# A change to a kernel

A Trainium2 kernel in raw Bass for eight cores. Each change is traced through the code before it is run; then its result is given, and at the end why.

## The inputs

From the reference program:

~~~python
D_MODEL = 1024
BATCH = 8
SEQ = 2048
DEPTH = 2
N_A_LAYERS = DEPTH // 2
N_B_LAYERS = DEPTH - N_A_LAYERS
D_FF = 2816
LRU_WIDTH = D_MODEL
LRU_BLOCKS = 4
LRU_BLOCK_WIDTH = LRU_WIDTH // LRU_BLOCKS
CONV_WIDTH = 4
RG_C = 8.0
N_HEADS = 8
QK_DIM = 64
V_DIM = 2 * QK_DIM
KV_WIDTH = N_HEADS * (2 * QK_DIM + V_DIM)
ROPE_THETA = 10000.0
Q_BLOCK = 128
EPS = 1e-6
kernel_name = "yoco_hawk_diffattn_macaron"
def setup_inputs(seed: int = 0) -> dict:
    key = jax.random.key(seed)
    ks = jax.random.split(key, 32)
    f32 = jnp.float32
    nrm = lambda k, shape, fan_in: jax.random.normal(k, shape, f32) * (fan_in ** -0.5)
    gain = lambda k, shape: 1.0 + 0.02 * jax.random.normal(k, shape, f32)
    small = lambda k, shape: 0.01 * jax.random.normal(k, shape, f32)
    R = LRU_WIDTH
    u = jax.random.uniform(ks[14], (N_A_LAYERS, R), f32, 0.9, 0.999)
    a0 = u ** (1.0 / RG_C)
    rg_lambda = jnp.log(a0) - jnp.log1p(-a0)
    return {
        "x": jax.random.normal(ks[0], (BATCH, SEQ, D_MODEL), f32),
        "ffn1_norm": gain(ks[1], (DEPTH, D_MODEL)),
        "ffn1_w_in": nrm(ks[2], (DEPTH, D_MODEL, 2 * D_FF), D_MODEL),
        "ffn1_w_out": nrm(ks[3], (DEPTH, D_FF, D_MODEL), D_FF),
        "mix_norm": gain(ks[4], (DEPTH, D_MODEL)),
        "ffn2_norm": gain(ks[5], (DEPTH, D_MODEL)),
        "ffn2_w_in": nrm(ks[6], (DEPTH, D_MODEL, 2 * D_FF), D_MODEL),
        "ffn2_w_out": nrm(ks[7], (DEPTH, D_FF, D_MODEL), D_FF),
        "rg_w_in": nrm(ks[8], (N_A_LAYERS, D_MODEL, 2 * R), D_MODEL),
        "rg_b_in": small(ks[9], (N_A_LAYERS, 2 * R)),
        "rg_conv_w": nrm(ks[10], (N_A_LAYERS, CONV_WIDTH, R), CONV_WIDTH),
        "rg_conv_b": small(ks[11], (N_A_LAYERS, R)),
        "rg_gate_w": nrm(ks[12], (N_A_LAYERS, LRU_BLOCKS, LRU_BLOCK_WIDTH, 2 * LRU_BLOCK_WIDTH), LRU_BLOCK_WIDTH),
        "rg_gate_b": small(ks[13], (N_A_LAYERS, LRU_BLOCKS, 2 * LRU_BLOCK_WIDTH)),
        "rg_lambda": rg_lambda,
        "rg_w_out": nrm(ks[15], (N_A_LAYERS, R, D_MODEL), R),
        "rg_b_out": small(ks[16], (N_A_LAYERS, D_MODEL)),
        "kv_norm": gain(ks[17], (D_MODEL,)),
        "w_kv": nrm(ks[18], (D_MODEL, KV_WIDTH), D_MODEL),
        "diff_w_q": nrm(ks[19], (N_B_LAYERS, D_MODEL, N_HEADS * 2 * QK_DIM), D_MODEL),
        "diff_lambda": 0.1 * jax.random.normal(ks[20], (N_B_LAYERS, 4, QK_DIM), f32),
        "diff_subln": gain(ks[21], (N_B_LAYERS, V_DIM)),
        "diff_w_o": nrm(ks[22], (N_B_LAYERS, N_HEADS * V_DIM, D_MODEL), N_HEADS * V_DIM),
        "final_norm": gain(ks[23], (D_MODEL,)),
    }
~~~

## The kernel

This version passes the check below. Parts that the changes do not touch are left out, as marked.

~~~python
import math
from contextlib import ExitStack
import numpy as np
import ml_dtypes
import concourse.bass as bass
import concourse.mybir as mybir
from concourse.bass_utils import run_bass_kernel_spmd
F32 = mybir.dt.float32
BF16 = mybir.dt.bfloat16
AF = mybir.ActivationFunctionType
ALU = mybir.AluOpType
T = 2048
D = 1024
KD = 8
FF = 2816
NFF = 22
NB = 512
NTB = 4
EPS = 1e-6
GRAN = 64
LAMBDA_INIT = 0.8 - 0.6 * math.exp(-0.3 * 1)
ALL_STAGES = ("ffn1_0", "rg", "ffn2_0", "ffn1_1", "attn", "ffn2_1")
CV = {}
# ... lines 24 to 30 left out
NCV = _c
DV = {}
# ... lines 33 to 38 left out
NDV = _c
class Arena:
    def __init__(self, name, nbytes):
        n = (nbytes + GRAN - 1) // GRAN + 1
        self.name = name
        self.last_w = [None] * n
        self.readers = [None] * n
class Ref:
    __slots__ = ("ap", "rngs")
    def __init__(self, ap, rngs):
        self.ap = ap
        self.rngs = rngs
# ... lines 51 to 102 left out
class Prog:
    ENGS = ("pe", "act", "dve", "pool", "sp")
    def __init__(self):
        self.ops = {e: [] for e in self.ENGS}
        self.dma_count = {}
        self.seq = 0
    def add(self, eng, fn, reads=(), writes=(), dma=None, n_dma=1):
        op = Op()
        op.eng = eng
        op.fn = fn
        op.inc = False
        op.semval = None
        op.dma_sem = dma
        op.dma_val = None
        self.seq += 1
        op.seq = self.seq
        deps = {}
        def add_dep(o):
            if o is None:
                return
            if o.dma_sem is not None:
                key = ("dma", id(o))
            else:
                if o.eng == eng and eng == "pe":
                    return
                key = o.eng
            cur = deps.get(key)
            if cur is None or o.seq > cur.seq:
                deps[key] = o
        for r in reads:
            for (ar, lo, hi) in r.rngs:
                for g in range(lo // GRAN, (hi - 1) // GRAN + 1):
                    add_dep(ar.last_w[g])
        for w in writes:
            for (ar, lo, hi) in w.rngs:
                for g in range(lo // GRAN, (hi - 1) // GRAN + 1):
                    add_dep(ar.last_w[g])
                    rd = ar.readers[g]
                    if rd:
                        for o in rd.values():
                            add_dep(o)
        rkey = eng if dma is None else ("dma", id(op))
        for r in reads:
            for (ar, lo, hi) in r.rngs:
                for g in range(lo // GRAN, (hi - 1) // GRAN + 1):
                    rd = ar.readers[g]
                    if rd is None:
                        rd = ar.readers[g] = {}
                    rd[rkey] = op
        for w in writes:
            for (ar, lo, hi) in w.rngs:
                for g in range(lo // GRAN, (hi - 1) // GRAN + 1):
                    ar.last_w[g] = op
                    ar.readers[g] = None
        op.deps = list(deps.values())
        if dma is not None:
            c = self.dma_count.get(dma, 0) + n_dma
            self.dma_count[dma] = c
            op.dma_val = 16 * c
        self.ops[eng].append(op)
        return op
    def emit(self, nc):
        for e in self.ENGS:
            for op in self.ops[e]:
                for d in op.deps:
                    if d.dma_sem is None:
                        d.inc = True
        for e in self.ENGS:
            c = 0
            for op in self.ops[e]:
                if op.inc and op.dma_sem is None:
                    c += 1
                    op.semval = c
        with ExitStack() as es:
            sems = {}
            for e in ("pe", "act", "dve", "pool"):
                sems[e] = es.enter_context(nc.semaphore("s_" + e))
            for name in self.dma_count:
                sems[name] = es.enter_context(nc.semaphore("d_" + name))
            block = es.enter_context(nc.Block())
            def run(e, engobj):
                known = {}
                for op in self.ops[e]:
                    need = {}
                    for d in op.deps:
                        if d.dma_sem is not None:
                            key, v = d.dma_sem, d.dma_val
                        else:
                            key, v = d.eng, d.semval
                        if known.get(key, 0) >= v:
                            continue
                        if need.get(key, 0) < v:
                            need[key] = v
                    for key, v in need.items():
                        engobj.wait_ge(sems[key], v)
                        known[key] = v
                    if op.fn is not None:
                        ins = op.fn(engobj)
                        if op.dma_sem is not None:
                            for one in (ins if isinstance(ins, list) else [ins]):
                                one.then_inc(sems[op.dma_sem], 16)
                        elif op.inc:
                            ins.then_inc(sems[e], 1)
            @block.tensor
            def _(eng):
                run("pe", eng)
            @block.scalar
            def _(eng):
                run("act", eng)
            @block.vector
            def _(eng):
                run("dve", eng)
            @block.gpsimd
            def _(eng):
                run("pool", eng)
            @block.sync
            def _(eng):
                run("sp", eng)
def build_program(stages=ALL_STAGES):
    nc = bass.Bass("TRN2", target_bir_lowering=False)
    P = Prog()
    def dram_in(name, shape, dt=F32):
        return nc.dram_tensor(name, list(shape), dt, kind="ExternalInput").ap()
# ... lines 226 to 238 left out
    outT = nc.dram_tensor("outT", [D, T], F32, kind="ExternalOutput").ap()
    hs_d = nc.dram_tensor("h_spill", [NTB, 128, KD, NB], F32, kind="Internal").ap()
    with ExitStack() as es:
        es.enter_context(nc.allow_low_precision("bf16 matmul operands, fp32 accumulation"))
        def sb(name, nbytes):
            h = es.enter_context(nc.sbuf_tensor(name, [128, nbytes // 4], F32))
            return Arena(name, nbytes), h[:]
# ... lines 246 to 248 left out
        aR2, hR2 = sb("R2", R2_BYTES)
        EC_BYTES = (NCV + NDV) * 4 + 1024
        aE, hE = sb("EC", EC_BYTES)
        def B0(off, dt, dims):
            return Buf(aR0, hR0, off, dt, dims)
        def B1(off, dt, dims):
            return Buf(aR1, hR1, off, dt, dims)
        def B2(off, dt, dims):
            return Buf(aR2, hR2, off, dt, dims)
        def BS(off, dt, dims):
            return Buf(aR2, hR2, 57344 + off, dt, dims)
        class St:
            pass
        S = St()
        S.HT = B0(0, F32, (KD, T))
        S.XN = B1(0, BF16, (KD, T))
        XC = B1(32768, BF16, (KD, T))
        CVB = Buf(aE, hE, 0, F32, (NCV,))
        DVB = Buf(aE, hE, NCV * 4, F32, (NDV,))
        C16 = Buf(aE, hE, (NCV + NDV) * 4, BF16, (4, 128))
        hP = es.enter_context(nc.psum_tensor("ps", [128, 8 * NB], F32))
        aP = Arena("ps", 8 * NB * 4)
        PSB = Buf(aP, hP[:], 0, F32, (8, NB))
        def PS(i, c0=0, c1=NB):
            return PSB[:, i, c0:c1]
        def cv(name, c=0, n=1):
            o = CV[name] + c
            return CVB[:, o:o + n]
        def dv(name, c=0, n=1):
            o = DV[name] + c
            return DVB[:, o:o + n]
        ONESM = C16[:, 0, :]
        IDENT = C16[:, 1, :]
        TRI2 = C16[:, 2:4, :]
        def MM(out, lhsT, rhs, start, stop, shared=False):
            P.add("pe", lambda e: e.matmul(out.ap, lhsT.ap, rhs.ap, start=start, stop=stop, skip_group_check=shared),
                  reads=[lhsT, rhs], writes=[out])
        def TR(out, in_, ident):
            P.add("pe", lambda e: e.transpose(out.ap, in_.ap, ident.ap), reads=[in_, ident], writes=[out])
        def _a(x):
            return x.ap if isinstance(x, Ref) else x
        def ACT(out, in_, func, bias=0.0, scale=1.0):
            rd = [in_] + [x for x in (bias, scale) if isinstance(x, Ref)]
            P.add("act", lambda e: e.activation(out.ap, in_.ap, func, bias=_a(bias), scale=_a(scale)),
                  reads=rd, writes=[out])
        def TS(eng, out, in0, s1, s2, op0, op1=None):
            rd = [in0] + [x for x in (s1, s2) if isinstance(x, Ref)]
            if op1 is None:
                P.add(eng, lambda e: e.tensor_scalar(out.ap, in0.ap, _a(s1), None, op0), reads=rd, writes=[out])
            else:
                P.add(eng, lambda e: e.tensor_scalar(out.ap, in0.ap, _a(s1), _a(s2), op0, op1), reads=rd, writes=[out])
        def STT(eng, out, in0, s, in1, op0, op1):
            rd = [in0, in1] + ([s] if isinstance(s, Ref) else [])
            P.add(eng, lambda e: e.scalar_tensor_tensor(out.ap, in0.ap, _a(s), in1.ap, op0, op1), reads=rd, writes=[out])
        def TT(eng, out, in0, in1, op):
            P.add(eng, lambda e: e.tensor_tensor(out.ap, in0.ap, in1.ap, op), reads=[in0, in1], writes=[out])
        def SIGFIN(x):
            TS("dve", x, x, 1.0, None, ALU.add)
            P.add("dve", lambda e: e.reciprocal(x.ap, x.ap), reads=[x], writes=[x])
        def CP(eng, out, in_):
            P.add(eng, lambda e: e.tensor_copy(out.ap, in_.ap), reads=[in_], writes=[out])
        def DMA(eng, out, in_, sem, reads=(), writes=()):
            oa = out.ap if isinstance(out, Ref) else out
            ia = in_.ap if isinstance(in_, Ref) else in_
            return P.add(eng, lambda e: e.dma_start(out=oa, in_=ia), reads=reads, writes=writes, dma=sem)
        DMA("sp", CVB[:, :], cvec_d, "cvec", writes=[CVB[:, :]])
        DMA("sp", C16[:, :, :], c16_d.rearrange("p (a b) -> p a b", a=4), "c16", writes=[C16[:, :, :]])
        xT_v = xT.rearrange("(c p) t -> p c t", p=128)
        for tb in range(NTB):
            r = S.HT[:, :, tb * NB:(tb + 1) * NB]
            DMA("sp", r, xT_v[:, :, tb * NB:(tb + 1) * NB], "x%d" % tb, writes=[r])
        SQ = [BS(i * 1024, BF16, (NB,)) for i in range(4)]
        RSTD = [BS(4096 + i * 2048, F32, (NB,)) for i in range(2)]
        SG = [BS(8192 + i * 2048, F32, (NB,)) for i in range(2)]
        cnt = {"sq": 0, "rstd": 0, "sg": 0, "pp": 0, "po": 0}
        def norm_n1(tb):
            ts = slice(tb * NB, (tb + 1) * NB)
            pn = PS(7)
            for c in range(KD):
                sq = SQ[cnt["sq"] % 4][:, :]
                cnt["sq"] += 1
                ACT(sq, S.HT[:, c, ts], AF.Square)
                MM(pn, ONESM, sq, c == 0, c == KD - 1)
            rstd = RSTD[tb % 2][:, :]
            ACT(rstd, pn, AF.Ln, bias=EPS)
            ACT(rstd, rstd, AF.Exp, scale=-0.5)
        def norm_n2(tb, gains_dsts):
            ts = slice(tb * NB, (tb + 1) * NB)
            rstd = RSTD[tb % 2][:, :]
            for gname, dst in gains_dsts:
                for c in range(KD):
                    STT("dve", dst(c, tb), S.HT[:, c, ts], cv(gname, c), rstd, ALU.mult, ALU.mult)
        def emit_norm(gains_dsts):
            for tb in range(NTB):
                norm_n1(tb)
                norm_n2(tb, gains_dsts)
        class NormTail:
            def __init__(self, gains_dsts, post=None):
                self.g = gains_dsts
                self.post = post
            def _n2(self, tb):
                norm_n2(tb, self.g)
                if self.post is not None:
                    self.post(tb)
            def after_tb(self, k):
                if k >= 2:
                    self._n2(k - 2)
                if k >= 1:
                    norm_n1(k - 1)
            def finish(self):
                self._n2(NTB - 2)
                norm_n1(NTB - 1)
                self._n2(NTB - 1)
        def dst_of(get):
            return lambda c, tb: get()[:, c, tb * NB:(tb + 1) * NB]
        FGROUPS = [[0, 1, 2, 3, 4], [5, 6, 7, 8, 9], [10, 11, 12, 13], [14, 15, 16, 17], [18, 19, 20, 21]]
        G = B2(0, BF16, (5, T))
        WIN = [B2(20480 + i * 4096, BF16, (2, KD, 128)) for i in range(4)]
        WOUT = [B2(36864 + i * 2048, BF16, (D,)) for i in range(10)]
        def emit_ffn(which, l, tail=None, between=None):
# ... lines 369 to 371 left out
            def load_win(m):
                s = m % 4
                r = WIN[s][:, :, :, :]
                DMA("pool", r, w_in[:, :, :, m, :], "win%d" % s, writes=[r])
            def load_wout(m):
                s = m % 10
                r = WOUT[s][:, :]
                DMA("pool", r, w_out[:, m, :], "wout%d" % s, writes=[r])
# ... lines 380 to 383 left out
            for gi, grp in enumerate(FGROUPS):
                for j, m in enumerate(grp):
                    if m + 3 < NFF:
                        load_win(m + 3)
                    W = WIN[m % 4]
# ... lines 389 to 420 left out
        def emit_rg(tail=None):
            WRI = B2(0, BF16, (KD, 2 * D))
            WRG = B2(32768, BF16, (4, 2, 512))
            WRO = B2(40960, BF16, (KD, D))
# ... lines 425 to 440 left out
            def tb_(i, n=NB, dt=F32):
                return B1(32768 + i * 2048, dt, (n,))
            HG = B1(32768 + 0, BF16, (KD, NB))
            XB = B1(32768 + 4 * 2048, F32, (NB + 4,))
            XCF = [[tb_(6), tb_(7)], [BS(14336, F32, (NB,)), BS(18432, F32, (NB,))]]
            XCB = [[B1(32768 + 8 * 2048, BF16, (NB,)), B1(32768 + 8 * 2048 + 1024, BF16, (NB,))],
                   [B1(32768 + 13 * 2048, BF16, (NB,)), B1(32768 + 13 * 2048 + 1024, BF16, (NB,))]]
            TSETS = [[tb_(9), tb_(10), tb_(11), tb_(12), None, tb_(14)],
                     [tb_(15), BS(8192, F32, (NB,)), BS(10240, F32, (NB,)),
                      BS(12288, F32, (NB,)), None, BS(16384, F32, (NB,))]]
            KG = math.sqrt(2.0 / math.pi)
# ... lines 452 to 468 left out
            def stage_cast(i):
                sl = i % 2
                for jj in range(2):
                    ACT(XCB[sl][jj][:, :], XCF[sl][jj][:, :], AF.Copy)
            def stage_b(i, part):
# ... lines 474 to 476 left out
                def ctx(jj):
                    return 2 * n + jj, XCF[sl][jj][:, :], TSETS[jj]
                def st_gb_mm(jj):
                    c, xc, (B4, B5, B6, B7, B8, B9) = ctx(jj)
                    pgb = PS(3 if jj == 0 else 5)
                    for kc in range(KD):
                        MM(pgb, WRI[:, kc, c * 128:(c + 1) * 128], S.XN[:, kc, ts], kc == 0, kc == KD - 1)
                    ACT(B9[:, :], pgb, AF.Gelu_apprx_tanh, bias=cv("rg_b_in", c))
# ... lines 485 to 493 left out
                def st_v(jj):
                    c, xc, (B4, B5, B6, B7, B8, B9) = ctx(jj)
                    TT("pool", B9[:, :], B8[:, :], B8[:, :], ALU.mult)
                    TS("pool", B9[:, :], B9[:, :], 0.044715, 1.0, ALU.mult, ALU.add)
                    TT("pool", B9[:, :], B9[:, :], B8[:, :], ALU.mult)
                def st_r1(jj):
                    c, xc, (B4, B5, B6, B7, B8, B9) = ctx(jj)
                    ACT(B5[:, :], B5[:, :], AF.Ln, bias=1.0)
                def st_r2(jj):
                    c, xc, (B4, B5, B6, B7, B8, B9) = ctx(jj)
                    ACT(B5[:, :], B5[:, :], AF.Exp, scale=-1.0)
                def st_a(jj):
                    c, xc, (B4, B5, B6, B7, B8, B9) = ctx(jj)
                    ACT(B6[:, :], B5[:, :], AF.Exp, scale=dv("c8", c))
                    ACT(B7[:, :], B5[:, :], AF.Exp, scale=dv("c16", c))
                def st_ln(jj):
                    c, xc, (B4, B5, B6, B7, B8, B9) = ctx(jj)
                    ACT(B4[:, :], B4[:, :], AF.Ln, bias=1.0)
                    ACT(B7[:, :], B7[:, :], AF.Ln, bias=1.0, scale=-1.0)
                    STT("dve", B7[:, :], B7[:, :], 0.5, B4[:, :], ALU.mult, ALU.subtract)
                def st_m(jj):
                    c, xc, (B4, B5, B6, B7, B8, B9) = ctx(jj)
                    ACT(B7[:, :], B7[:, :], AF.Exp)
                    TT("dve", B4[:, :], B7[:, :], xc, ALU.mult)
                def st_scan(jj):
                    c, xc, (B4, B5, B6, B7, B8, B9) = ctx(jj)
                    hs = B5[:, :]
                    P.add("dve", lambda e, hs=hs, c=c, B6=B6, B4=B4: e.tensor_tensor_scan(
                        hs.ap, B6[:, :].ap, B4[:, :].ap, dv("hst", c).ap, ALU.mult, ALU.add),
                        reads=[B6[:, :], B4[:, :], dv("hst", c)], writes=[hs])
                    CP("pool", dv("hst", c), B5[:, NB - 1:NB])
                def st_g1(jj):
                    c, xc, (B4, B5, B6, B7, B8, B9) = ctx(jj)
                    ACT(B9[:, :], B9[:, :], AF.Exp, scale=-2.0 * KG)
                def st_g2(jj):
                    c, xc, (B4, B5, B6, B7, B8, B9) = ctx(jj)
                    ACT(B9[:, :], B9[:, :], AF.Ln, bias=1.0)
                def st_g3(jj):
                    c, xc, (B4, B5, B6, B7, B8, B9) = ctx(jj)
                    ACT(B9[:, :], B9[:, :], AF.Exp, scale=-1.0)
                def st_hg(jj):
                    c, xc, (B4, B5, B6, B7, B8, B9) = ctx(jj)
                    TT("pool", HG[:, c, :], B5[:, :], B9[:, :], ALU.mult)
                parts = {"b1a": (st_gb_mm, st_gates_mm, st_r1, st_r2, st_a),
                         "b1b": (st_ln,),
                         "b2": (st_m, st_scan, st_hg)}
                for st in parts[part]:
                    for jj in range(2):
                        st(jj)
            def outproj(tb):
                ts = slice(tb * NB, (tb + 1) * NB)
                for mo in range(KD):
                    po = PS(4 + cnt["po"] % 2)
                    cnt["po"] += 1
                    for kc in range(KD):
                        MM(po, WRO[:, kc, mo * 128:(mo + 1) * 128], HG[:, kc, :], kc == 0, kc == KD - 1)
                    STT("dve", S.HT[:, mo, ts], po, cv("rg_b_out", mo), S.HT[:, mo, ts], ALU.add, ALU.add)
            stage_a(0)
            stage_cast(0)
            pending = None
            for i in range(len(items)):
                stage_b(i, "b1a")
                if i + 1 < len(items):
                    stage_a(i + 1)
                if pending is not None:
                    outproj(pending)
                    if tail is not None:
                        tail.after_tb(pending)
                    pending = None
                stage_b(i, "b1b")
                stage_b(i, "b2")
                if i + 1 < len(items):
                    stage_cast(i + 1)
                if items[i][1] == 3:
                    pending = items[i][0]
            outproj(pending)
            if tail is not None:
                tail.after_tb(pending)
                tail.finish()
        ROPE = B2(0, F32, (2, T))
        XST = [B2(16384 + i * 1024, BF16, (NB,)) for i in range(4)]
        WQ = B2(20480, BF16, (KD, 256))
        WK = B2(24576, BF16, (KD, 256))
        WV = B2(28672, BF16, (KD, 256))
        VVB = [B2(32768, BF16, (16, 2, 130)), B0(32768, BF16, (16, 2, 130))]
        KTB = [B2(41088, BF16, (2, T)), B0(41088, BF16, (2, T))]
        QTB = [B2(49280, BF16, (2, T)), B0(49280, BF16, (2, T))]
        PT = [B2(57472 + i * 2048, BF16, (2, NB)) for i in range(3)]
        TT4 = [B2(63616 + i * 2048, F32, (NB,)) for i in range(5)]
        OP = B2(73856, F32, (4, 128))
        SQF = B0(57472, F32, (4, 128))
        OSB = B0(59520, F32, (8, 129))
        ONB2 = [B0(63680, BF16, (4, 128)), B2(75904, BF16, (4, 128))]
        OT = B0(0, BF16, (8, T))
        HT2 = B1(0, F32, (KD, T))
        XN2 = B0(32768, BF16, (KD, T))
        WO = B2(0, BF16, (KD, D))
        WOF = [B2(20480 + i * 4096, F32, (D,)) for i in range(3)]
        PSS = [Buf(aP, hP[:], 4096 * b, F32, (2, NB)) for b in range(2)]
        PTR = Buf(aP, hP[:], 7 * 2048, BF16, (4, 128))
        att = {"t": 0, "x": 0, "g": 0}
        def load_pair_w(dst, src, p, sem):
            r = dst[:, :, :]
            DMA("pool", r, src[p], sem, writes=[r])
        def proj_units(p, kinds, banks):
            VV, KT, QT = VVB[p % 2], KTB[p % 2], QTB[p % 2]
            def v_unit(t, bank):
                def mm(kc):
                    return lambda: MM(PS(bank, 0, 256), XC[:, kc, t * 128:(t + 1) * 128], WV[:, kc, :], kc == 0, kc == KD - 1)
                def done():
                    src = PS(bank, 0, 256)
                    dst = VV[:, t, :, 0:128]
                    P.add("act", lambda e: e.activation(dst.ap, src.ap.rearrange("p (a b) -> p a b", a=2), AF.Copy),
                          reads=[src], writes=[dst])
                return [mm(kc) for kc in range(KD)], done, 0.5
            def half(W, src, dst, tb, which, bank, hold):
                ts = slice(tb * NB, (tb + 1) * NB)
                def mm(kc):
                    return lambda: MM(PS(bank), W[:, kc, which * 128:(which + 1) * 128], src()[:, kc, ts], kc == 0, kc == KD - 1)
                def done():
                    cosr, sinr = ROPE[:, 0, ts], ROPE[:, 1, ts]
                    ta = TT4[att["t"] % 4][:, :]
                    tc = TT4[(att["t"] + 1) % 4][:, :]
                    att["t"] += 2
                    if which == 0:
                        TT("dve", ta, PS(bank), cosr, ALU.mult)
                        TT("dve", tc, PS(bank), sinr, ALU.mult)
                        hold[:] = [ta, tc]
                        return
                    TT("dve", ta, PS(bank), sinr, ALU.mult)
                    TT("dve", tc, PS(bank), cosr, ALU.mult)
                    ac, as_ = hold
                    x = att["x"] % 2
                    att["x"] += 1
                    x1, x2 = XST[2 * x], XST[2 * x + 1]
                    TT("dve", x1[:, :], ac, ta, ALU.subtract)
                    TT("dve", x2[:, :], tc, as_, ALU.add)
                    w = dst[:, :, ts]
                    def go(e):
                        out = []
                        for hf, xs in ((0, x1), (1, x2)):
                            for hm in range(4):
                                q0 = (hm % 2) * 64 + hf * 32
                                out.append(e.dma_start(out=dst[q0:q0 + 32, hm // 2, ts].ap,
                                                       in_=xs[hm * 32:hm * 32 + 32, :].ap))
                        return out
                    P.add("sp", go, reads=[x1[:, :], x2[:, :]], writes=[w], dma="sc%d" % x, n_dma=8)
                return [mm(kc) for kc in range(KD)], done, 1.0
            makers = []
            for kind in kinds:
                if kind[0] == "V":
                    for t in kind[1]:
                        makers.append(lambda bank, t=t: v_unit(t, bank))
                else:
                    W, src, dst = (WK, lambda: XC, KT) if kind[0] == "K" else (WQ, lambda: S.XN, QT)
                    for tb in kind[1]:
                        hold = []
                        for which in range(2):
                            makers.append(lambda bank, tb=tb, which=which, hold=hold, W=W, src=src, dst=dst:
                                          half(W, src, dst, tb, which, bank, hold))
                makers.append(("end", kind[0]))
            return makers
        class Filler:
            def __init__(self, makers, banks, on_end):
                self.makers = list(makers)
                self.banks = banks
                self.on_end = on_end
                self.cur = None
                self.n = 0
            def emit(self, budget):
                while budget > 0:
                    if self.cur is None:
                        for fn in S.at_boundary:
                            fn()
                        S.at_boundary = []
                        while self.makers and isinstance(self.makers[0], tuple):
                            self.on_end(self.makers.pop(0)[1])
                        if not self.makers:
                            return
                        bank = self.banks[self.n % len(self.banks)]
                        self.n += 1
                        self.cur = list(self.makers.pop(0)(bank))
                        self.cur[0] = list(self.cur[0])
                    mms, done, cost = self.cur
                    mms.pop(0)()
                    budget -= cost
                    if not mms:
                        done()
                        self.cur = None
            def flush(self):
                self.emit(1e9)
        S.at_boundary = []
        def attn_weights():
            for kind, dst, src in (("V", WV, wv_d), ("K", WK, wk_d), ("Q", WQ, wq_d)):
                load_pair_w(dst, src, 0, "w" + kind)
        def next_w(p):
            def on_end(kind):
                if p + 1 < 4:
                    dst, src = {"V": (WV, wv_d), "K": (WK, wk_d), "Q": (WQ, wq_d)}[kind]
                    load_pair_w(dst, src, p + 1, "w" + kind)
            return on_end
        def attn_pre_kv():
            attn_weights()
# ... lines 697 to 699 left out
            P.add("dve", lambda e: e.memset(v0.ap, 1.0), writes=[v0])
            Filler(proj_units(0, [("V", range(0, 12))], None)[:-1], [0, 1, 2, 3], None).flush()
            Filler(proj_units(0, [("K", range(NTB))], None), [0, 1, 2, 3], next_w(0)).flush()
        def spill(tb):
            ts = slice(tb * NB, (tb + 1) * NB)
            r = S.HT[:, :, ts]
            S.spills.append(DMA("sp", hs_d[tb], r, "spill%d" % tb, reads=[r]))
        S.spills = []
        def emit_attn(tail=None):
            lp = TT4[0]
            TT("dve", lp[:, 0:64], cv("dlam", 0, 64), cv("dlam", 64, 64), ALU.mult)
            TT("dve", lp[:, 64:128], cv("dlam", 128, 64), cv("dlam", 192, 64), ALU.mult)
            for i in range(2):
                P.add("dve", lambda e, i=i: e.tensor_reduce(dv("lam_s", i).ap, lp[:, 64 * i:64 * i + 64].ap,
                                                            mybir.AxisListType.X, ALU.add),
                      reads=[lp[:, 64 * i:64 * i + 64]], writes=[dv("lam_s", i)])
            ACT(dv("lam_e", 0, 2), dv("lam_s", 0, 2), AF.Exp)
            TT("dve", dv("nlam"), dv("lam_e", 1), dv("lam_e", 0), ALU.subtract)
            TS("dve", dv("nlam"), dv("nlam"), -LAMBDA_INIT, None, ALU.add)
            TS("dve", dv("gsub"), cv("subln"), 1.0 - LAMBDA_INIT, None, ALU.mult)
            Filler(proj_units(0, [("Q", range(NTB)), ("V", range(12, 16))], None), [0, 1, 2, 3], next_w(0)).flush()
            v1 = VVB[1][:, :, :, 128:129]
            P.add("dve", lambda e: e.memset(v1.ap, 1.0), writes=[v1])
            steps = [(p, hd, qb, kt) for p in range(4) for hd in range(2) for qb in range(NTB)
                     for kt in range(4 * qb + 4)]
            nst = len(steps)
            def geom(i):
                p, hd, qb, kt = steps[i]
                j = kt - 4 * qb
                return j, (128 * j if j > 0 else 0)
            def s_stage(i):
                p, hd, qb, kt = steps[i]
                j, c0 = geom(i)
                KT, QT = KTB[p % 2], QTB[p % 2]
                ps = PSS[i % 2]
                for mp in range(2):
                    p0, p1 = 64 * mp, 64 * mp + 64
                    MM(ps[:, mp, c0:NB], KT[p0:p1, hd, kt * 128:(kt + 1) * 128],
                       QT[p0:p1, hd, qb * NB + c0:(qb + 1) * NB], True, True)
                pt = PT[i % 3]
                ACT(pt[:, :, c0:NB], ps[:, :, c0:NB], AF.Exp, scale=0.125)
                if j >= 0:
                    TT("pool", pt[:, :, c0:c0 + 128], pt[:, :, c0:c0 + 128], TRI2, ALU.mult)
            def pv_stage(i):
                p, hd, qb, kt = steps[i]
                j, c0 = geom(i)
                VV = VVB[p % 2]
                pt = PT[i % 3]
                qts = [q for q in range(4) if q != j and q * 128 >= c0] + ([j] if j >= 0 else [])
                first = set()
                for qt in qts:
                    for mp in range(2):
                        a = mp * 4 + qt
                        bank = 4 + a // 3
                        st = kt == 0 and bank not in first
                        first.add(bank)
                        o = PS(bank, (a % 3) * 129, (a % 3) * 129 + 129)
                        MM(o, pt[:, mp, qt * 128:(qt + 1) * 128], VV[:, kt, hd, 0:129], st, kt == 4 * qb + qt, shared=True)
            def epi_a(i):
                for g, (lo, hi) in enumerate(((0, 3), (3, 6), (6, 8))):
                    src = PS(4 + g, 0, (hi - lo) * 129)
                    dst = OSB[:, lo:hi, :]
                    P.add("dve", lambda e, src=src, dst=dst: e.tensor_copy(
                        dst.ap.rearrange("p a b -> p (a b)"), src.ap), reads=[src], writes=[dst])
                l8 = OSB[:, :, 128:129]
                r8 = dv("rcp", 0, 8)
                P.add("dve", lambda e: e.reciprocal(r8.ap, l8.ap.rearrange("p a b -> p (a b)")), reads=[l8], writes=[r8])
                TS("dve", dv("sc2", 0, 4), dv("rcp", 4, 4), dv("nlam"), None, ALU.mult)
                for qt in range(4):
                    TS("dve", OP[:, qt, :], OSB[:, qt, 0:128], dv("rcp", qt), None, ALU.mult)
                for qt in range(4):
                    STT("dve", OP[:, qt, :], OSB[:, 4 + qt, 0:128], dv("sc2", qt), OP[:, qt, :], ALU.mult, ALU.add)
                TT("dve", SQF[:, :, :], OP[:, :, :], OP[:, :, :], ALU.mult)
                s4 = dv("ss4", 0, 4)
                P.add("dve", lambda e: e.tensor_reduce(s4.ap, SQF[:, :, :].ap, mybir.AxisListType.X, ALU.add),
                      reads=[SQF[:, :, :]], writes=[s4])
            def epi_b(i, ONB):
                ACT(dv("rs4", 0, 4), dv("ss4", 0, 4), AF.Ln, bias=EPS, scale=1.0 / 128.0)
                ACT(dv("rs4", 0, 4), dv("rs4", 0, 4), AF.Exp, scale=-0.5)
                for qt in range(4):
                    TS("dve", ONB[:, qt, :], OP[:, qt, :], dv("rs4", qt), None, ALU.mult)
            def epi_c(ONB, h, qb):
                for qt in range(4):
                    TR(PTR[:, qt, :], ONB[:, qt, :], IDENT)
                dst = OT[:, h, qb * NB:(qb + 1) * NB]
                src = PTR[:, :, :]
                P.add("act", lambda e: e.activation(dst.ap, src.ap.rearrange("p a b -> p (a b)"), AF.Copy),
                      reads=[src], writes=[dst])
            def wo_chunk(hh):
                f = WOF[hh % 3][:, :]
                DMA("sp", f, w_o[0][hh * 128:(hh + 1) * 128, :], "wof%d" % (hh % 3), writes=[f])
                TS("dve", WO[:, hh, :], f, dv("gsub"), None, ALU.mult)
            def reload(tb):
                ts = slice(tb * NB, (tb + 1) * NB)
                w = HT2[:, :, ts]
                op = DMA("sp", w, hs_d[tb], "reload%d" % tb, writes=[w])
                op.deps.append(S.spills[tb])
            todo = []
            fill = None
            s_stage(0)
            for i in range(nst):
                p, hd, qb, kt = steps[i]
                if hd == 0 and qb == 0 and kt == 0:
                    fill = None
                    if p + 1 < 4:
                        fill = Filler(proj_units(p + 1, [("K", range(NTB)), ("Q", range(NTB)), ("V", range(16))], None),
                                      [7], next_w(p + 1))
                    else:
                        for tb in range(NTB):
                            reload(tb)
                if i + 1 < nst:
                    if steps[i + 1][0] != p and fill is not None:
                        fill.flush()
                    s_stage(i + 1)
                if fill is not None:
                    fill.emit(9.0 if kt == 0 else 1.7)
                elif S.at_boundary:
                    for fn in S.at_boundary:
                        fn()
                    S.at_boundary = []
                if p == 3 and hd == 0 and qb < 3 and kt in (1, 3, 5) and S.wo < 8:
                    wo_chunk(S.wo)
                    S.wo += 1
                pv_stage(i)
                for (due, fn) in [t for t in todo if t[0] <= i]:
                    fn()
                todo = [t for t in todo if t[0] > i]
                if kt == 4 * qb + 3:
                    epi_a(i)
                    h = 2 * p + hd
                    onb = ONB2[qb % 2]
                    todo.append((i + 3, lambda i=i, onb=onb: epi_b(i, onb)))
                    todo.append((i + 4, lambda onb=onb, h=h, qb=qb: S.at_boundary.append(lambda: epi_c(onb, h, qb))))
            for (due, fn) in todo:
                fn()
            for fn in S.at_boundary:
                fn()
            S.at_boundary = []
            while S.wo < 8:
                wo_chunk(S.wo)
                S.wo += 1
            S.HT = HT2
            S.XN = XN2
            for tb in range(NTB):
                for mo in range(KD):
                    ts = slice(tb * NB, (tb + 1) * NB)
                    po = PS(4 + cnt["po"] % 2)
                    cnt["po"] += 1
                    for hh in range(8):
                        MM(po, WO[:, hh, mo * 128:(mo + 1) * 128], OT[:, hh, ts], hh == 0, hh == 7)
                    TT("dve", S.HT[:, mo, ts], po, S.HT[:, mo, ts], ALU.add)
                if tail is not None:
                    tail.after_tb(tb)
            if tail is not None:
                tail.finish()
        S.wo = 0
        def norm_spec(st):
            xn, xc = dst_of(lambda: S.XN), dst_of(lambda: XC)
            if st == "ffn1_0":
                return [("ffn1_norm0", xn)]
            if st == "rg":
                return [("mix_norm0", xn)]
            if st == "ffn2_0":
                return [("ffn2_norm0", xn)]
            if st == "ffn1_1":
                return [("ffn1_norm1", xn), ("kv_norm", xc)]
            if st == "attn":
                return [("mix_norm1", xn)]
            if st == "ffn2_1":
                return [("ffn2_norm1", xn)]
            raise ValueError(st)
        OUTS = [B0(i * 16384, F32, (KD, NB)) for i in range(2)]
        outT_v = outT.rearrange("(c p) t -> p c t", p=128)
        out_ops = []
        def out_post(tb):
            ts = slice(tb * NB, (tb + 1) * NB)
            ob = OUTS[tb % 2]
            out_ops.append(DMA("sp", outT_v[:, :, ts], ob[:, :, :], "out%d" % (tb % 2), reads=[ob[:, :, :]]))
        final_tail = NormTail([("final_norm", lambda c, tb: OUTS[tb % 2][:, c, :])], post=out_post)
        emit_norm(norm_spec(stages[0]))
        for si, st in enumerate(stages):
            last = si == len(stages) - 1
            if last:
                tail = final_tail
            else:
                tail = NormTail(norm_spec(stages[si + 1]), post=spill if stages[si + 1] == "attn" else None)
            if st in ("ffn1_0", "ffn1_1"):
                emit_ffn("ffn1", int(st[-1]), tail, attn_pre_kv if st == "ffn1_1" else None)
            elif st in ("ffn2_0", "ffn2_1"):
                emit_ffn("ffn2", int(st[-1]), tail)
            elif st == "rg":
                emit_rg(tail)
            elif st == "attn":
                emit_attn(tail)
        fence = P.add("sp", None)
        fence.deps = list(out_ops) + [op for op in P.ops["sp"] if op.dma_sem is not None and op.dma_sem.startswith("spill")]
        P.emit(nc)
    return nc
def _host_consts():
# ... lines 899 to 903 left out
    rope = np.concatenate([np.tile(cos, (4, 1)), np.tile(sin, (4, 1))], axis=1).astype(np.float32)
# ... lines 905 to 912 left out
def _pair_cols(w):
    w = np.asarray(w, dtype=np.float32).reshape(KD, 128, 4, 2, 2, 2, 32)
    return np.ascontiguousarray(w.transpose(2, 1, 0, 5, 3, 4, 6)).reshape(4, 128, KD, 256)
def _pack_cvec(inp):
    cv = np.zeros((128, NCV), dtype=np.float32)
    def put(name, vec):
        vec = np.asarray(vec, dtype=np.float32).reshape(-1)
        n = vec.shape[0] // 128
        cv[:, CV[name]:CV[name] + n] = vec.reshape(n, 128).T
# ... lines 922 to 934 left out
_CACHE = {}
# ... lines 936 to 944 left out
    shared = {
        "cvec": cvec, "rope": rope, "c16": c16,
        "ffn1_w_in": np.ascontiguousarray(inputs["ffn1_w_in"], dtype=np.float32),
        "ffn1_w_out": np.ascontiguousarray(inputs["ffn1_w_out"], dtype=np.float32),
        "ffn2_w_in": np.ascontiguousarray(inputs["ffn2_w_in"], dtype=np.float32),
        "ffn2_w_out": np.ascontiguousarray(inputs["ffn2_w_out"], dtype=np.float32),
# ... lines 951 to 966 left out
def kernel(**inputs):
    res = run(inputs)
    out = np.stack([np.asarray(r["outT"], dtype=np.float32).T for r in res.results], axis=0)
    return np.ascontiguousarray(out)
~~~

## The check

Each version is built for the chip and then run in the instruction-level simulator with its race detector on. The run must end, and the outputs must be finite and agree with the reference within bounds. A version can fail by a data race, a semaphore race, a deadlock, NaN or inf, wrong values, a read of memory that it has not written, or a refusal by the build. The simulator fills memory that was never written with NaN and refuses most reads of bytes that still belong to an earlier tile.

## Change 1, to the kernel above

~~~diff
--- before.py
+++ after.py
@@ -279,7 +279,7 @@
             return DVB[:, o:o + n]
         ONESM = C16[:, 0, :]
         IDENT = C16[:, 1, :]
-        TRI2 = C16[:, 2:4, :]
+        TRI = C16[:, 2, :]
         def MM(out, lhsT, rhs, start, stop, shared=False):
             P.add("pe", lambda e: e.matmul(out.ap, lhsT.ap, rhs.ap, start=start, stop=stop, skip_group_check=shared),
                   reads=[lhsT, rhs], writes=[out])
@@ -589,8 +589,7 @@
         XN2 = B0(32768, BF16, (KD, T))
         WO = B2(0, BF16, (KD, D))
         WOF = [B2(20480 + i * 4096, F32, (D,)) for i in range(3)]
-        PSS = [Buf(aP, hP[:], 4096 * b, F32, (2, NB)) for b in range(2)]
-        PTR = Buf(aP, hP[:], 7 * 2048, BF16, (4, 128))
+        PTRB = {b: Buf(aP, hP[:], b * 2048, BF16, (4, 128)) for b in (6, 7)}
         att = {"t": 0, "x": 0, "g": 0}
         def load_pair_w(dst, src, p, sem):
             r = dst[:, :, :]
@@ -660,23 +659,26 @@
                 self.on_end = on_end
                 self.cur = None
                 self.n = 0
+                self.credit = 0.0
+            def next_bank(self):
+                self.n += 1
+                return self.banks[self.n % len(self.banks)]
             def emit(self, budget):
-                while budget > 0:
+                self.credit = min(self.credit, 8.0) + budget
+                while self.credit > 0:
                     if self.cur is None:
                         for fn in S.at_boundary:
-                            fn()
+                            fn(self.next_bank())
                         S.at_boundary = []
                         while self.makers and isinstance(self.makers[0], tuple):
                             self.on_end(self.makers.pop(0)[1])
                         if not self.makers:
                             return
-                        bank = self.banks[self.n % len(self.banks)]
-                        self.n += 1
-                        self.cur = list(self.makers.pop(0)(bank))
+                        self.cur = list(self.makers.pop(0)(self.next_bank()))
                         self.cur[0] = list(self.cur[0])
                     mms, done, cost = self.cur
                     mms.pop(0)()
-                    budget -= cost
+                    self.credit -= cost
                     if not mms:
                         done()
                         self.cur = None
@@ -720,8 +722,9 @@
             Filler(proj_units(0, [("Q", range(NTB)), ("V", range(12, 16))], None), [0, 1, 2, 3], next_w(0)).flush()
             v1 = VVB[1][:, :, :, 128:129]
             P.add("dve", lambda e: e.memset(v1.ap, 1.0), writes=[v1])
-            steps = [(p, hd, qb, kt) for p in range(4) for hd in range(2) for qb in range(NTB)
+            steps = [(p, hd, qb, kt) for p in range(3) for hd in range(2) for qb in range(NTB)
                      for kt in range(4 * qb + 4)]
+            steps += [(3, hd, qb, kt) for qb in range(NTB) for hd in range(2) for kt in range(4 * qb + 4)]
             nst = len(steps)
             def geom(i):
                 p, hd, qb, kt = steps[i]
@@ -731,60 +734,79 @@
                 p, hd, qb, kt = steps[i]
                 j, c0 = geom(i)
                 KT, QT = KTB[p % 2], QTB[p % 2]
-                ps = PSS[i % 2]
+                pt = PT[i % 3]
                 for mp in range(2):
                     p0, p1 = 64 * mp, 64 * mp + 64
-                    MM(ps[:, mp, c0:NB], KT[p0:p1, hd, kt * 128:(kt + 1) * 128],
+                    MM(PS((2 * i + mp) % 3, c0, NB), KT[p0:p1, hd, kt * 128:(kt + 1) * 128],
                        QT[p0:p1, hd, qb * NB + c0:(qb + 1) * NB], True, True)
-                pt = PT[i % 3]
-                ACT(pt[:, :, c0:NB], ps[:, :, c0:NB], AF.Exp, scale=0.125)
-                if j >= 0:
-                    TT("pool", pt[:, :, c0:c0 + 128], pt[:, :, c0:c0 + 128], TRI2, ALU.mult)
+                for mp in range(2):
+                    ACT(pt[:, mp, c0:NB], PS((2 * i + mp) % 3, c0, NB), AF.Exp, scale=0.125)
+                    if j >= 0:
+                        TT("pool", pt[:, mp, c0:c0 + 128], pt[:, mp, c0:c0 + 128], TRI, ALU.mult)
             def pv_stage(i):
                 p, hd, qb, kt = steps[i]
                 j, c0 = geom(i)
                 VV = VVB[p % 2]
                 pt = PT[i % 3]
-                qts = [q for q in range(4) if q != j and q * 128 >= c0] + ([j] if j >= 0 else [])
+                order = [(q, mp) for mp in range(2) for q in range(4) if q != j and q * 128 >= c0]
+                order += [(j, mp) for mp in range(2)] if j >= 0 else []
                 first = set()
-                for qt in qts:
-                    for mp in range(2):
-                        a = mp * 4 + qt
-                        bank = 4 + a // 3
-                        st = kt == 0 and bank not in first
-                        first.add(bank)
-                        o = PS(bank, (a % 3) * 129, (a % 3) * 129 + 129)
-                        MM(o, pt[:, mp, qt * 128:(qt + 1) * 128], VV[:, kt, hd, 0:129], st, kt == 4 * qb + qt, shared=True)
-            def epi_a(i):
+                for qt, mp in order:
+                    a = mp * 4 + qt
+                    bank = 3 + a // 3
+                    st = kt == 0 and bank not in first
+                    first.add(bank)
+                    o = PS(bank, (a % 3) * 129, (a % 3) * 129 + 129)
+                    MM(o, pt[:, mp, qt * 128:(qt + 1) * 128], VV[:, kt, hd, 0:129], st, kt == 4 * qb + qt, shared=True)
+            def epi_copy():
                 for g, (lo, hi) in enumerate(((0, 3), (3, 6), (6, 8))):
-                    src = PS(4 + g, 0, (hi - lo) * 129)
+                    src = PS(3 + g, 0, (hi - lo) * 129)
                     dst = OSB[:, lo:hi, :]
-                    P.add("dve", lambda e, src=src, dst=dst: e.tensor_copy(
-                        dst.ap.rearrange("p a b -> p (a b)"), src.ap), reads=[src], writes=[dst])
+                    if g == 2:
+                        P.add("act", lambda e, src=src, dst=dst: e.activation(
+                            dst.ap.rearrange("p a b -> p (a b)"), src.ap, AF.Copy), reads=[src], writes=[dst])
+                    else:
+                        P.add("dve", lambda e, src=src, dst=dst: e.tensor_copy(
+                            dst.ap.rearrange("p a b -> p (a b)"), src.ap), reads=[src], writes=[dst])
+            def epi_1():
                 l8 = OSB[:, :, 128:129]
                 r8 = dv("rcp", 0, 8)
                 P.add("dve", lambda e: e.reciprocal(r8.ap, l8.ap.rearrange("p a b -> p (a b)")), reads=[l8], writes=[r8])
                 TS("dve", dv("sc2", 0, 4), dv("rcp", 4, 4), dv("nlam"), None, ALU.mult)
                 for qt in range(4):
                     TS("dve", OP[:, qt, :], OSB[:, qt, 0:128], dv("rcp", qt), None, ALU.mult)
+            def epi_2():
                 for qt in range(4):
                     STT("dve", OP[:, qt, :], OSB[:, 4 + qt, 0:128], dv("sc2", qt), OP[:, qt, :], ALU.mult, ALU.add)
+            def epi_3():
                 TT("dve", SQF[:, :, :], OP[:, :, :], OP[:, :, :], ALU.mult)
                 s4 = dv("ss4", 0, 4)
                 P.add("dve", lambda e: e.tensor_reduce(s4.ap, SQF[:, :, :].ap, mybir.AxisListType.X, ALU.add),
                       reads=[SQF[:, :, :]], writes=[s4])
-            def epi_b(i, ONB):
+            def epi_4():
                 ACT(dv("rs4", 0, 4), dv("ss4", 0, 4), AF.Ln, bias=EPS, scale=1.0 / 128.0)
                 ACT(dv("rs4", 0, 4), dv("rs4", 0, 4), AF.Exp, scale=-0.5)
+            def epi_5(ONB):
                 for qt in range(4):
                     TS("dve", ONB[:, qt, :], OP[:, qt, :], dv("rs4", qt), None, ALU.mult)
-            def epi_c(ONB, h, qb):
+            def epi_6(ONB, h, qb, bank):
+                PTR = PTRB[bank]
                 for qt in range(4):
                     TR(PTR[:, qt, :], ONB[:, qt, :], IDENT)
                 dst = OT[:, h, qb * NB:(qb + 1) * NB]
                 src = PTR[:, :, :]
                 P.add("act", lambda e: e.activation(dst.ap, src.ap.rearrange("p a b -> p (a b)"), AF.Copy),
                       reads=[src], writes=[dst])
+                if h == 7:
+                    for mo in range(KD):
+                        fill.makers.append(lambda bank, mo=mo, qb=qb: wo_unit(qb, mo, bank))
+            def wo_unit(tb, mo, bank):
+                ts = slice(tb * NB, (tb + 1) * NB)
+                def mm(hh):
+                    return lambda: MM(PS(bank), WO[:, hh, mo * 128:(mo + 1) * 128], OT[:, hh, ts], hh == 0, hh == 7)
+                def done():
+                    TT("dve", HT2[:, mo, ts], PS(bank), HT2[:, mo, ts], ALU.add)
+                return [mm(hh) for hh in range(8)], done, 1.0
             def wo_chunk(hh):
                 f = WOF[hh % 3][:, :]
                 DMA("sp", f, w_o[0][hh * 128:(hh + 1) * 128, :], "wof%d" % (hh % 3), writes=[f])
@@ -795,29 +817,23 @@
                 op = DMA("sp", w, hs_d[tb], "reload%d" % tb, writes=[w])
                 op.deps.append(S.spills[tb])
             todo = []
-            fill = None
+            fill = Filler([], [6, 7], None)
             s_stage(0)
             for i in range(nst):
                 p, hd, qb, kt = steps[i]
-                if hd == 0 and qb == 0 and kt == 0:
-                    fill = None
+                if i == 0 or steps[i - 1][0] != p:
                     if p + 1 < 4:
-                        fill = Filler(proj_units(p + 1, [("K", range(NTB)), ("Q", range(NTB)), ("V", range(16))], None),
-                                      [7], next_w(p + 1))
+                        fill.makers += proj_units(p + 1, [("K", range(NTB)), ("Q", range(NTB)), ("V", range(16))], None)
+                        fill.on_end = next_w(p + 1)
                     else:
                         for tb in range(NTB):
                             reload(tb)
                 if i + 1 < nst:
-                    if steps[i + 1][0] != p and fill is not None:
+                    if steps[i + 1][0] != p:
                         fill.flush()
                     s_stage(i + 1)
-                if fill is not None:
-                    fill.emit(9.0 if kt == 0 else 1.7)
-                elif S.at_boundary:
-                    for fn in S.at_boundary:
-                        fn()
-                    S.at_boundary = []
-                if p == 3 and hd == 0 and qb < 3 and kt in (1, 3, 5) and S.wo < 8:
+                fill.emit((9.0 if kt == 0 else 1.7) if p < 3 else (4.0 if kt == 0 else 1.5))
+                if p == 3 and S.wo < 8 and i % 2 == 0:
                     wo_chunk(S.wo)
                     S.wo += 1
                 pv_stage(i)
@@ -825,33 +841,30 @@
                     fn()
                 todo = [t for t in todo if t[0] > i]
                 if kt == 4 * qb + 3:
-                    epi_a(i)
+                    epi_copy()
                     h = 2 * p + hd
                     onb = ONB2[qb % 2]
-                    todo.append((i + 3, lambda i=i, onb=onb: epi_b(i, onb)))
-                    todo.append((i + 4, lambda onb=onb, h=h, qb=qb: S.at_boundary.append(lambda: epi_c(onb, h, qb))))
+                    todo.append((i + 1, epi_1))
+                    todo.append((i + 1, epi_2))
+                    todo.append((i + 2, epi_3))
+                    todo.append((i + 3, epi_4))
+                    todo.append((i + 3, lambda onb=onb: epi_5(onb)))
+                    todo.append((i + 4, lambda onb=onb, h=h, qb=qb: S.at_boundary.append(
+                        lambda bank: epi_6(onb, h, qb, bank))))
             for (due, fn) in todo:
                 fn()
-            for fn in S.at_boundary:
-                fn()
-            S.at_boundary = []
-            while S.wo < 8:
-                wo_chunk(S.wo)
-                S.wo += 1
             S.HT = HT2
             S.XN = XN2
+            fill.emit(16.0)
             for tb in range(NTB):
-                for mo in range(KD):
-                    ts = slice(tb * NB, (tb + 1) * NB)
-                    po = PS(4 + cnt["po"] % 2)
-                    cnt["po"] += 1
-                    for hh in range(8):
-                        MM(po, WO[:, hh, mo * 128:(mo + 1) * 128], OT[:, hh, ts], hh == 0, hh == 7)
-                    TT("dve", S.HT[:, mo, ts], po, S.HT[:, mo, ts], ALU.add)
-                if tail is not None:
-                    tail.after_tb(tb)
-            if tail is not None:
-                tail.finish()
+                norm_n1(tb)
+                if tb > 0:
+                    tail._n2(tb - 1)
+                if tb < NTB - 2:
+                    fill.emit(24.0)
+                else:
+                    fill.flush()
+            tail._n2(NTB - 1)
         S.wo = 0
         def norm_spec(st):
             xn, xc = dst_of(lambda: S.XN), dst_of(lambda: XC)
~~~

### Trace

1. The diff in order, facts only.
   - `TRI2` (two planes) becomes `TRI = C16[:, 2, :]`.
   - `PSS` and `PTR` go. `PTRB` gives BF16 views of banks 6 and 7.
   - `Filler` keeps `self.credit`, capped at 8 before each budget is added, and gets `next_bank`. Boundary functions now receive a bank.
   - `steps` for p = 3 is reordered to qb outer, hd inner.
   - `s_stage` uses banks `(2 * i + mp) % 3`, that is 0 to 2. Exp and mask are done per map.
   - `pv_stage` accumulates in banks 3 to 5.
   - The epilogue is split into `epi_copy` and `epi_1` to `epi_6`. ACT copies bank 5.
   - `epi_6` for h == 7 appends eight `wo_unit` makers on banks 6 and 7.
   - `wo_chunk` is issued at even i in p = 3. The `while S.wo < 8` loop is gone.
   - The tail mixes `norm_n1` (bank 7) with `fill.emit`.

2. Score banks. Step 0 takes banks 0 and 1, step 1 takes 2 and 0, step 2 takes 1 and 2. In step 1 the mp = 1 matmul writes bank 0, read by step 0's ACT. `PS(...)` gives each access its arena range, so the matmul depends on that ACT through `readers`. Both sides use the same c0. Each access touches a single bank, and the next full write of a bank waits for the last reader, so no two engines meet there.

3. Mask. The old operand covered planes 2 and 3. The new one covers plane 2, shape 128, against `pt[:, mp, c0:c0 + 128]`, also 128. Whether planes 2 and 3 hold the same triangle is in the omitted `_host_consts` lines. GpSimd touches SBUF only, which the Trainium skill page on PSUM requires.

4. PV groups. Is each bank started once? At kt = 0, qb = 0, j = 0, the order is (1,0), (2,0), (3,0), (1,1), (2,1), (3,1), (0,0), (0,1). The a values are 1, 2, 3, 5, 6, 7, 0, 4 on banks 3, 3, 4, 4, 5, 5, 3, 4. The starts fall on a = 1, 3 and 6, once per bank. The other slots find their bits clear and overwrite, as the skill page "PSUM — Partial Sum Buffer" states for later groups on disjoint columns. This holds.

5. `epi_copy` against the next step. Do the ACT copy of bank 5 and the DVE copies of banks 3 and 4 meet the next PV start? The first PV matmul writing a bank has WAR dependencies only on granules it touches. Slot a = 1 spans bytes 516 to 1032 of bank 3, and the single copy of bank 3 read all those granules, so the whole copy is awaited. The banks are distinct between ACT and DVE. Closed.

6. OSB, OP and SQF reuse. With 4-step groups the next `epi_copy` comes at i + 4. `epi_1` and `epi_2` are due at i + 1, `epi_3` at i + 2, `epi_5` at i + 3, all emitted before it. Program order is right, and the arena turns it into waits.

7. Is WO complete before `wo_unit` reads it? Each p holds 2·(4+8+12+16) = 80 steps, so p = 3 starts at i = 240, which is even. With `if p == 3 and S.wo < 8 and i % 2 == 0`, chunks 0 to 7 are emitted at local steps 0, 2, 4, 6, 8, 10, 12 and 14. Within a step this line comes after `fill.emit`.

8. When do the first units appear? Locals 0 to 3 are (qb 0, hd 0) and locals 4 to 7 are (qb 0, hd 1), so h = 7, qb = 0 ends at local 7. `todo.append((i + 4, ...))` fires at local 11 after `pv_stage`. The boundary function then runs inside `fill.emit` of local 12, and `epi_6` appends eight makers.

9. Does credit limit the first unit? From the flush until local 12 no makers exist, so `emit` returns with its credit kept. Credit settles at `min(credit, 8.0) + 1.5` = 9.5. Local 12 has kt = 4, again 1.5. With 9.5, ten matmuls of cost 1.0 are popped: all eight of unit (tb 0, mo 0), then hh 0 and 1 of mo 1. Unit 0 therefore includes `WO[:, 6, 0:128]` and `WO[:, 7, 0:128]`.

10. At that point chunks 0 to 5 are emitted. Chunk 6 follows later in local 12, chunk 7 in local 14. `add` derives dependencies only from ops already added, so the matmuls for hh = 6 and 7 take the previous writer, and the later `TS` into WO merely waits for PE's read. The order is enforced, and it is the wrong order; this is no race.

11. What bytes are read? WO is `B2(0, BF16, (KD, D))`, and hh = 6 starts at byte 12288, hh = 7 at 14336. `ROPE = B2(0, F32, (2, T))` covers bytes 0 to 16384, with the sine plane from 8192. So 256 bytes per partition of sines at tokens 1024 to 1087 and 1536 to 1599 are read as BF16. They are written memory, used by the pair 3 rotations, and no simulator NaN fill.

12. Finite or not? Each F32 sine gives two BF16 values. The upper half is a plausible sine. The lower half is mantissa bits 15 to 0, whose BF16 exponent is mantissa bits 14 to 7. `np.tile(sin, (4, 1))` leaves 32 distinct rows, so 32 · 128 = 4096 distinct values. About 1 in 256 has that field all ones, some 16 of them, nearly all NaN patterns. Others have magnitudes near 1e30 and more. The sine computation is in omitted lines, but the cast to float32 is printed. A NaN weight makes its output channel NaN in bank 6 or 7, and `done` adds it into HT2 for tokens 0 to 511. `norm_n1(0)` sums over channels through ONESM and spreads it to all channels.

13. Do later units suffer? After local 12, mo 1 gets hh 2 at local 13, hh 3 and 4 at local 14, hh 5 at local 15, and hh 6 and 7 at local 16, after chunk 7. Only unit 0 reads the old bytes.

14. The tail, briefly. Budgets from local 12 through 79 add to 122.5, so 123 matmuls are out. `emit(16.0)` makes 139, and two `emit(24.0)` make 163 and 187. `norm_n1(2)` needs 24 units, or 192 matmuls, so it sums the squares of the mo = 7 chunk of tb 2 without its attention term.

15. At 163 the filler is three matmuls into unit 20. Its bank index is n = 96 projection units + 32 `epi_6` calls + 21 = 149, odd, hence bank 7. `norm_n1(1)` then restarts bank 7 in the middle of that accumulation. Both faults come after step 12.

16. Weighing. Steps 9 to 12 follow from the static emission order, so they hold on every schedule, and they come first in time. The tail faults of steps 14 and 15 are also fixed by the order but come later. No unordered access or cycle was found. The expected result is NaN, from sine bytes read as BF16 weights.

Verdict before the run: it produces NaN or inf (chance of passing: 3 in 100).

### Result

The version produced NaN or inf.

~~~text
NonfiniteError: R2 has 40 nan elements, 0.244140625%
~~~

## Trying a fix

Steps 9 to 11 found it: 40 elements at 0.244140625% make a 128 by 128 operand, one `WO` block in `R2`, still sine bytes. Chunks 6 and 7 must precede local step 12; issuing one per step supplies that. The tail slips of steps 14 and 15 are mended too.

~~~diff
--- before.py
+++ after.py
@@ -664,4 +664,8 @@
                 self.n += 1
                 return self.banks[self.n % len(self.banks)]
+            def settle(self, left):
+                while self.cur is not None or len(self.makers) > left:
+                    self.credit = 0.0
+                    self.emit(1.0)
             def emit(self, budget):
                 self.credit = min(self.credit, 8.0) + budget
@@ -834,5 +838,5 @@
                     s_stage(i + 1)
                 fill.emit((9.0 if kt == 0 else 1.7) if p < 3 else (4.0 if kt == 0 else 1.5))
-                if p == 3 and S.wo < 8 and i % 2 == 0:
+                if p == 3 and S.wo < 8:
                     wo_chunk(S.wo)
                     S.wo += 1
@@ -858,4 +862,5 @@
             fill.emit(16.0)
             for tb in range(NTB):
+                fill.settle(KD * (NTB - 1 - tb))
                 norm_n1(tb)
                 if tb > 0:
~~~

Chunks 0 to 7 are now emitted at local steps 0 to 7, before the first unit at 12. `settle` closes any open unit before `norm_n1` takes bank 7 and leaves at most 24, 16, 8 and 0 makers, so each block is complete: 18, 21, 24 and 32 units. The DMAs into three `WOF` slots stay ordered by the arena. A left-out line or a fault hidden behind the NaN is the remaining risk. Chance of passing: 90 in 100.

The patched version passed the check.

The run confirms that the patch cures the fault on the printed order; the patched version was not run on a chip. It passed as a whole, so `fill.settle` is not proven alone, and no run showed the tail faults by themselves. The patch gives up the spacing of `wo_chunk` over even steps and the partly finished unit before `norm_n1`: five more matmuls close unit 17 ahead of the first one.

## Why change 1 failed

The deciding rule is in the code: `add` takes dependencies only from ops already added, so a write emitted late merely waits for the read. The original kernel was safe because it emitted its output projection after the last step, when all eight chunks were out (two at qb 0, three each at qb 1 and qb 2). A chip would follow the same emitted order and multiply the same stale bytes, so it would be harmed (not run).

The trace in hindsight. The forecast before the run was right, and steps 7 to 11 decided it. Step 2 is false in "Both sides use the same c0": step 0 has c0 = 0 and step 1 has c0 = 128. The ranges still overlap up to `NB`, so the dependency stands. Step 12 leaned on left-out sine lines; the NaN elements settle that doubt. Step 3 left the mask planes open, and the patched version, which passed, still uses `TRI`. Step 11 gives 256 bytes per partition for both token ranges; that is the size of each, and the two make 512. Step 14 calls 122.5 the sum of the budgets; they add to 114.5, and the saved credit of 8.0 makes up the rest. Its 123 matmuls stand, and so do the second faults of steps 14 and 15, though the NaN hid them from the run. The patched version has neither: with `settle`, 24 units are finished before `norm_n1(2)` and no unit is open when bank 7 is restarted.

To carry over. When a write and its readers are emitted on separate schedules, check that each read is emitted after the write it needs, because dependencies taken from already emitted ops cannot catch a read placed before its write. With a budgeted filler, count the saved-up credit when placing the reads.
